# Rescheduling of the sample block's input preparation and of its convolution-state output in the streaming phase

A Trainium2 kernel in Tile, reviewed for correctness before it was run.

## The reference

~~~python
import jax, jax.numpy as jnp
from jax import lax
import numpy as np
D_MODEL = 1024
BATCH = 1
SEQ = 4096
DEPTH = 2
DEC_BATCH = 1
DEC_SEQ = 64
PAST_LEN = 256
CHUNK = 64
N_A = DEPTH // 2
N_B = DEPTH - N_A
D_CONV = D_MODEL
CONV_WIDTH = 31
N_HEADS = 16
N_KV_HEADS = 2
GROUP = N_HEADS // N_KV_HEADS
HEAD_DIM = 64
ATTN_DIM = N_HEADS * HEAD_DIM
KV_DIM = N_KV_HEADS * HEAD_DIM
WINDOW = 128
WINDOW_CHUNKS = WINDOW // CHUNK
EPS = 1e-6
NEG_INF = -1e30
kernel_name = 'streaming_conformer_swa_sink_yoco'
def rmsnorm(x, g):
    xf = x.astype(jnp.float32)
    y = xf * lax.rsqrt(jnp.mean(xf * xf, axis=-1, keepdims=True) + EPS)
    return (y * g.astype(jnp.float32)).astype(x.dtype)
def layernorm(x, g, b):
    xf = x.astype(jnp.float32)
    mu = jnp.mean(xf, axis=-1, keepdims=True)
    xc = xf - mu
    y = xc * lax.rsqrt(jnp.mean(xc * xc, axis=-1, keepdims=True) + EPS)
    return (y * g.astype(jnp.float32) + b.astype(jnp.float32)).astype(x.dtype)
def alibi_slopes():
    h = jnp.arange(1, N_HEADS + 1, dtype=jnp.float32)
    return (2.0 ** (-8.0 * h / N_HEADS)).reshape(N_KV_HEADS, GROUP)
def conformer_conv_layer(x, hist, pre_g, w_in, b_in, w_dw, b_dw, ln_g, ln_b, w_out, b_out, post_g):
    h = rmsnorm(x, pre_g)
    z = h @ w_in + b_in
    a, gl, gate = jnp.split(z, 3, axis=-1)
    u = a * jax.nn.sigmoid(gl)
    u_hist = jnp.concatenate([hist, u], axis=1)
    c = lax.conv_general_dilated(u_hist, w_dw[:, None, :], (1,), 'VALID',
                                 dimension_numbers=('NWC', 'WIO', 'NWC'),
                                 feature_group_count=D_CONV) + b_dw
    c = jax.nn.silu(layernorm(c, ln_g, ln_b)) * jax.nn.silu(gate)
    y = c @ w_out + b_out
    return x + rmsnorm(y, post_g), u_hist[:, -(CONV_WIDTH - 1):]
def sink_alibi_attention(q, k, v, q_pos, k_pos, sinks):
    s = jnp.einsum('bnqkgd,bnskd->bnkgqs', q.astype(jnp.float32) * (HEAD_DIM ** -0.5),
                   k.astype(jnp.float32))
    qp = q_pos[:, :, None]
    kp = k_pos[:, None, :]
    dist = jnp.abs(qp - kp).astype(jnp.float32)
    dchunk = qp // CHUNK - kp // CHUNK
    valid = (kp >= 0) & (dchunk >= 0) & (dchunk <= WINDOW_CHUNKS)
    s = s - alibi_slopes()[None, None, :, :, None, None] * dist[None, :, None, None]
    s = jnp.where(valid[None, :, None, None], s, NEG_INF)
    sink = sinks.astype(jnp.float32).reshape(N_KV_HEADS, GROUP)[None, None, :, :, None, None]
    m = jnp.maximum(jnp.max(s, axis=-1, keepdims=True), sink)
    p = jnp.exp(s - m)
    denom = jnp.sum(p, axis=-1, keepdims=True) + jnp.exp(sink - m)
    o = jnp.einsum('bnkgqs,bnskd->bnqkgd', p / denom, v.astype(jnp.float32))
    return o.astype(q.dtype)
def banded_context(k, v):
    B, T = k.shape[:2]
    nc = T // CHUNK
    pad = WINDOW_CHUNKS * CHUNK
    kp = jnp.pad(k, ((0, 0), (pad, 0), (0, 0), (0, 0))).reshape(B, nc + WINDOW_CHUNKS, CHUNK, N_KV_HEADS, HEAD_DIM)
    vp = jnp.pad(v, ((0, 0), (pad, 0), (0, 0), (0, 0))).reshape(B, nc + WINDOW_CHUNKS, CHUNK, N_KV_HEADS, HEAD_DIM)
    kb = jnp.concatenate([kp[:, j:j + nc] for j in range(WINDOW_CHUNKS + 1)], axis=2)
    vb = jnp.concatenate([vp[:, j:j + nc] for j in range(WINDOW_CHUNKS + 1)], axis=2)
    q_pos = jnp.arange(T, dtype=jnp.int32).reshape(nc, CHUNK)
    k_pos = ((jnp.arange(nc, dtype=jnp.int32)[:, None] - WINDOW_CHUNKS) * CHUNK
             + jnp.arange((WINDOW_CHUNKS + 1) * CHUNK, dtype=jnp.int32)[None, :])
    return kb, vb, q_pos, k_pos
def sample_context(k_all, v_all, n_new):
    L = k_all.shape[1]
    q_pos = (PAST_LEN + jnp.arange(n_new, dtype=jnp.int32))[None, :]
    k_pos = (PAST_LEN + n_new - L + jnp.arange(L, dtype=jnp.int32))[None, :]
    return k_all[:, None], v_all[:, None], q_pos, k_pos
def swa_layer(x, ctx, pre_g, w_in, sinks, w_out, post_g):
    kb, vb, q_pos, k_pos = ctx
    B, T = x.shape[:2]
    h = rmsnorm(x, pre_g)
    z = h @ w_in
    q, gate = jnp.split(z, 2, axis=-1)
    q = q.reshape(B, q_pos.shape[0], q_pos.shape[1], N_KV_HEADS, GROUP, HEAD_DIM)
    o = sink_alibi_attention(q, kb, vb, q_pos, k_pos, sinks).reshape(B, T, ATTN_DIM)
    y = (o * jax.nn.silu(gate)) @ w_out
    return x + rmsnorm(y, post_g)
def setup_inputs(seed: int = 0) -> dict:
    key = jax.random.key(seed)
    ks = jax.random.split(key, 24)
    f32 = jnp.float32
    def nrm(k, shape, scale):
        return jax.random.normal(k, shape, f32) * scale
    rows = min(WINDOW, PAST_LEN)
    return {
        'x_prompt': nrm(ks[0], (BATCH, SEQ, D_MODEL), 1.0),
        'x_sample': nrm(ks[1], (DEC_BATCH, DEC_SEQ, D_MODEL), 1.0),
        'state_conv': nrm(ks[2], (N_A, DEC_BATCH, CONV_WIDTH - 1, D_CONV), 0.5),
        'cache_k': nrm(ks[3], (DEC_BATCH, rows, N_KV_HEADS, HEAD_DIM), 1.0),
        'cache_v': nrm(ks[4], (DEC_BATCH, rows, N_KV_HEADS, HEAD_DIM), 1.0),
        'a_pre_g': 1.0 + nrm(ks[5], (N_A, D_MODEL), 0.05),
        'a_w_in': nrm(ks[6], (N_A, D_MODEL, 3 * D_CONV), D_MODEL ** -0.5),
        'a_b_in': nrm(ks[7], (N_A, 3 * D_CONV), 0.02),
        'a_w_dw': nrm(ks[8], (N_A, CONV_WIDTH, D_CONV), CONV_WIDTH ** -0.5),
        'a_b_dw': nrm(ks[9], (N_A, D_CONV), 0.02),
        'a_ln_g': 1.0 + nrm(ks[10], (N_A, D_CONV), 0.05),
        'a_ln_b': nrm(ks[11], (N_A, D_CONV), 0.02),
        'a_w_out': nrm(ks[12], (N_A, D_CONV, D_MODEL), D_CONV ** -0.5),
        'a_b_out': nrm(ks[13], (N_A, D_MODEL), 0.02),
        'a_post_g': 1.0 + nrm(ks[14], (N_A, D_MODEL), 0.05),
        'kv_g': 1.0 + nrm(ks[15], (D_MODEL,), 0.05),
        'w_kv': nrm(ks[16], (D_MODEL, 2 * KV_DIM), D_MODEL ** -0.5),
        'b_pre_g': 1.0 + nrm(ks[17], (N_B, D_MODEL), 0.05),
        'b_w_in': nrm(ks[18], (N_B, D_MODEL, 2 * ATTN_DIM), D_MODEL ** -0.5),
        'b_sinks': nrm(ks[19], (N_B, N_HEADS), 0.5),
        'b_w_out': nrm(ks[20], (N_B, ATTN_DIM, D_MODEL), ATTN_DIM ** -0.5),
        'b_post_g': 1.0 + nrm(ks[21], (N_B, D_MODEL), 0.05),
    }
def reference(x_prompt, x_sample, state_conv, cache_k, cache_v,
              a_pre_g, a_w_in, a_b_in, a_w_dw, a_b_dw, a_ln_g, a_ln_b, a_w_out, a_b_out, a_post_g,
              kv_g, w_kv, b_pre_g, b_w_in, b_sinks, b_w_out, b_post_g):
    def trunk(x, conv_hist, k_prefix, v_prefix):
        B, T = x.shape[:2]
        new_hist = []
        ctx = None
        k_all = None
        v_all = None
        for layer in range(DEPTH):
            if layer < N_A:
                i = layer
                x, h = conformer_conv_layer(x, conv_hist[i], a_pre_g[i], a_w_in[i], a_b_in[i],
                                            a_w_dw[i], a_b_dw[i], a_ln_g[i], a_ln_b[i],
                                            a_w_out[i], a_b_out[i], a_post_g[i])
                new_hist.append(h)
                if layer == N_A - 1:
                    kv = rmsnorm(x, kv_g) @ w_kv
                    k = kv[..., :KV_DIM].reshape(B, T, N_KV_HEADS, HEAD_DIM)
                    v = kv[..., KV_DIM:].reshape(B, T, N_KV_HEADS, HEAD_DIM)
                    if k_prefix is None:
                        k_all, v_all = k, v
                        ctx = banded_context(k, v)
                    else:
                        k_all = jnp.concatenate([k_prefix.astype(k.dtype), k], axis=1)
                        v_all = jnp.concatenate([v_prefix.astype(v.dtype), v], axis=1)
                        ctx = sample_context(k_all, v_all, T)
            else:
                j = layer - N_A
                x = swa_layer(x, ctx, b_pre_g[j], b_w_in[j], b_sinks[j], b_w_out[j], b_post_g[j])
        return x, jnp.stack(new_hist, axis=0), k_all[:, -WINDOW:], v_all[:, -WINDOW:]
    zero_hist = jnp.zeros((N_A, x_prompt.shape[0], CONV_WIDTH - 1, D_CONV), x_prompt.dtype)
    y_prompt, conv_p, k_p, v_p = trunk(x_prompt, zero_hist, None, None)
    y_sample, conv_s, k_s, v_s = trunk(x_sample, state_conv.astype(x_sample.dtype), cache_k, cache_v)
    return (y_prompt, y_sample, conv_p, conv_s, k_p, v_p, k_s, v_s)
_drawn_inputs = setup_inputs
def setup_inputs(seed=0):
    import zlib
    import numpy as np
    out = dict(_drawn_inputs(seed))
    spreads = {}
    factors = {'a_ln_b': 2.735, 'b_sinks': 3.232}
    for name, (base, spread) in spreads.items():
        noise = np.random.default_rng([zlib.crc32(name.encode()), seed]).standard_normal(out[name].shape)
        drawn = base * np.exp(spread * noise) if base else spread * noise
        out[name] = __import__('jax').numpy.asarray(drawn.astype(out[name].dtype))
    for name, factor in factors.items():
        out[name] = (out[name] * factor).astype(out[name].dtype)
    return out
~~~

## The kernel before

This version deadlocked:

~~~text
DeadlockException: Deadlock detected!
Tile us_1_3157 (needed by I-3158, InstTensorCopy from kernel.py::663) is waiting for a slot of tag 'us' of pool 'tiny' (bufs=1); all of that tag's slots are held by us_0_2810.
Tile early_0_8914 (needed by I-8918, InstDMACopy from kernel.py::291) is waiting for a slot of tag 'w' of pool 'weights' (bufs=13); all of that tag's slots are held by prods_126, w_a_00_79, w_a_01_80, w_a_10_81, w_a_11_82, w_gl_00_83, w_gl_01_84, w_gl_10_85, w_gl_11_86, w_gt_00_87, w_gt_01_88, w_gt_10_89, w_gt_11_90.
Tile x_8_0_2215 (needed by I-2216, InstDMACopy from kernel.py::397) is waiting for a slot of tag 'big' of pool 'wk' (bufs=6); all of that tag's slots are held by hT_1_0_330, hT_1_1_331, hT_1_2_332, hT_1_3_333, x_3_0_2068, x_3_1_2169.
Tile ps_gt_1_5_2367 (needed by I-2368, InstMatmult from kernel.py::164) is waiting for a slot of tag 'mm' of pool 'ps' (bufs=3); all of that tag's slots are held by ps_a_0_7_2310, ps_gl_0_7_2264, ps_gt_1_4_2338.
Tile u_2_2_3433 (needed by I-3434, InstTensorCopy from kernel.py::663) is waiting for a slot of tag 'u' of pool 'pa' (bufs=4); all of that tag's slots are held by u_0_6_2249, u_0_7_2335, u_2_0_2755, u_2_1_3102.
If the tiles on a line above must be live at the same time, raise bufs= for their tag or give some of them another tag.
  line 1593, in kernel: with _tile.TileContext(nc, schedule_with_timeline_sim=True) as tc:
~~~

Parts that the change does not touch are left out, as marked.

~~~python
from collections import deque
from contextlib import ExitStack
import numpy as np
import concourse.bass as bass
import concourse.tile as tile
from concourse import mybir
from concourse.masks import make_identity
from concourse._compat import with_exitstack
F16 = mybir.dt.float16
F32 = mybir.dt.float32
AF = mybir.ActivationFunctionType
ALU = mybir.AluOpType
PSUM = bass.MemoryType.PSUM
DRAM = bass.MemoryType.DRAM
P = 128
D = 1024
KB = D // P
G4 = P // 4
GF = D // 4
W31 = 31
HALO = W31 - 1
CH = 64
NH = 16
HD = 64
WIN = 128
EPS = 1e-6
SX = 16.0
SW = 64.0
SP = SX * SW
SQ = 4.0
SN = 512.0
TA = 512
TB = 256
KH = KB // 2
HN = 512
NSLOT = 13
POOL_TAPS = 11
SPLIT_FIRST = ("ps_gl_0_0", "ps_a_0_0", "ps_gl_1_0", "ps_a_1_0")
END_F = 0.7
SAMP_AT = 2
TC = 2 * TA
HALVES = 2
EARLY = 10
Y_SB = 10
LA_LAST = {36: -6, 39: -5, 43: -4}
LA_TAIL = ((), (-3,), (), (-2,), (), (-1,), (), ())
OA_TAIL = (1, 1, 1, 1, 1, 1, 1, 1)
LA_ORDER = (
# ... lines 49 to 51 left out
EARLY_D = 5.0
TAIL_D = 0.5
TAIL_P = 5.2
EARLY_P = 10.0
PER = 9.7
SHARE = (0.2, 0.1, 0.2, 0.1, 0.2, 0.2)
G_AT = 2
R_DW, R_DWB, R_LG, R_LB, R_BIN, R_HIST = 0, 31, 32, 33, 34, 37
NROW = R_HIST + HALO
# ... lines 61 to 66 left out
):
    nc = tc.nc
    x_p = ins["x_prompt"][0]
    x_s = ins["x_sample"][0]
    y_p, y_s, cv_p, cv_s, ck_p, cvv_p, ck_s, cvv_s = outs
    y_p, y_s = y_p[0], y_s[0]
    SEQ = x_p.shape[0]
    NS = x_s.shape[0]
    NT = SEQ + NS
    cpool = ctx.enter_context(tc.tile_pool(name="const", bufs=1))
    wpool = ctx.enter_context(tc.tile_pool(name="weights", bufs=1))
    dpool = ctx.enter_context(tc.tile_pool(name="scratch", bufs=1, space=DRAM))
    pst = ctx.enter_context(tc.tile_pool(name="ps", bufs=2, space=PSUM))
    def ps_mm(shape, name):
        return pst.tile(shape, F32, tag="mm", name=name, bufs=3)
    pcv, pacc = {}, {}
    def ps_cv(shape, name):
        return pcv["pool"].tile(shape, F32, tag="cv", name=name)
    def ps_s2(shape, name):
        return pst.tile(shape, F32, tag="s2", name=name, bufs=1)
# ... lines 87 to 94 left out
    ident = cpool.tile([P, P], F32, name="ident")
    make_identity(nc, ident)
    neghalf = cpool.tile([P, 1], F32, name="neghalf")
    nc.gpsimd.memset(neghalf, -0.5)
    gsc = cpool.tile([P, 3, KB], F32, name="gsc")
    fold = cpool.tile([P, P], F32, name="fold")
    c_scr = dpool.tile([KB, P, NT], F32, name="c_scr")
    g_scr = dpool.tile([KB, P, NT], F32, name="g_scr")
    u_scr = dpool.tile([KB, P, HALO + CH], F32, name="u_scr")
    x1_scr = dpool.tile([NT, D], F32, name="x1_scr")
    def slot(shape, dt, name):
        return wpool.tile(shape, dt, tag="w", name=name, bufs=NSLOT)
# ... lines 107 to 144 left out
    def rstd_of(pool, ssq, np_, mul, add, name):
        r = pool.tile([P, 1], F32, tag="rr", name=name, bufs=6)
# ... lines 147 to 174 left out
    def transpose_x(xh, n, hi, lo, half, name):
        ps = pst.tile([P, 4, P], F32, tag="tr", name=f"pst_{name}_{half}")
# ... lines 177 to 182 left out
    wk = ctx.enter_context(tc.tile_pool(name="wk", bufs=1))
    tn = ctx.enter_context(tc.tile_pool(name="tiny", bufs=1))
    sm = main_w.enter_context(tc.tile_pool(name="sm", bufs=2))
    ones = sm.tile([P, P], F32, tag="ones", name="ones", bufs=1)
    nc.gpsimd.memset(ones, 1.0 / D)
    pt = sm.tile([P, KB, NROW], F32, tag="pt", name="pt", bufs=1)
    wdw = pt[:, :, R_DW : R_DW + W31]
    def big(shape, dt, name):
        return wk.tile(shape, dt, tag="big", name=name, bufs=6)
    def quad(shape, dt, name):
        return wk.tile(shape, dt, tag="quad", name=name, bufs=8)
    ltiles = [(i * P, P, x_p, i * P) for i in range(SEQ // P)]
    ltiles.append((SEQ, NS, x_s, 0))
    def column_sum(src, n, name):
        s4 = sm.tile([P, 4, P], F32, tag="s4", name=f"s4_{name}", bufs=2)
# ... lines 198 to 201 left out
    L = [dict(t=t) for t in ltiles]
# ... lines 203 to 213 left out
    def ln_mean(ti):
        n = L[ti]["t"][1]
        L[ti]["mu"] = mu = pst.tile([P, 512], F32, tag="tr", name=f"mu_{ti}")
# ... lines 217 to 231 left out
    def ln_var(ti):
# ... lines 233 to 235 left out
        r = sm.tile([P, 1], F32, tag="lnr", name=f"lnr_{ti}")
        nc.vector.tensor_scalar(r[:n], var[:n], scalar1=EPS, scalar2=None, op0=ALU.add)
        nc.gpsimd.tensor_tensor(out=r[:n], in0=r[:n], in1=neghalf[:n], op=ALU.pow)
        L[ti]["dg"] = dg = sm.tile([P, P], F32, tag="dg", name=f"dg_{ti}")
# ... lines 240 to 283 left out
    def pl_tile(tag, name):
        if rowv["early"] is None:
            return rowv["pool"].tile([P, D], F32, tag=tag, name=name)
# ... lines 287 to 316 left out
    def y_add(ti):
        n = L[ti]["t"][1]
        dst = L[ti]["dst"]
        ssq = tn.tile([P, 2], F32, tag="ssqy", name=f"sy_{ti}", bufs=4)
# ... lines 321 to 342 left out
    def y_add_sb(ti):
# ... lines 344 to 349 left out
        ssq = tn.tile([P, 1], F32, tag="ssqy", name=f"sy_{ti}", bufs=4)
# ... lines 351 to 362 left out
    la_fns.update(
        half0=out_half(0), half1=out_half(1),
        yadd=lambda ti: (y_add_sb if ti < Y_SB else y_add)(ti),
        yout=lambda ti: (y_out_sb if ti < Y_SB else y_out)(ti),
    )
    with ExitStack() as ph:
        pa = ph.enter_context(tc.tile_pool(name="pa", bufs=2, reuse_waits="tile"))
        pac = pacc["pool"] = ph.enter_context(tc.tile_pool(name="pac", bufs=1, space=PSUM))
        ba = pa.tile([P, KB], F32, tag="ba", name="ba", bufs=1)
        halo_p = pa.tile([P, KB, HALO], F32, tag="halo_p", name="halo_p", bufs=1)
        halo_s = pt[:, :, R_HIST : R_HIST + HALO]
        sizes = [TA] * (SEQ // TA)
        bl, sb = blocks(sizes)
        bl.append(sb)
        SB = len(bl) - 1
        def in_jobs(b):
            t0, T, xsrc, _, s0, samp = bl[b]
            hT = []
            def alloc():
                if samp:
                    hs = sm.tile([P, 4 * 4, NS], F16, tag="s4", name="hT_s", bufs=2)
# ... lines 384 to 386 left out
            def mk(i):
# ... lines 388 to 390 left out
                def load():
                    if b == 1:
                        tag = ("pacc", "pacc", "cout", "prod")[i]
                        box["x"] = pa.tile([P, TC], F32, tag=tag, name=f"x_{b}_{i}", bufs=1 + (i < 2))
# ... lines 395 to 397 left out
                def norm():
                    ssq = tn.tile([P, 1], F32, tag="ssqx", name=f"ssq_{b}_{i}", bufs=4)
                    junk = pa.tile([P, D], F16, tag="sig", name=f"junk_{b}_{i}")
                    nc.scalar.activation(junk[:n], box["x"][:n], AF.Square, scale=1.0 / SX, accum_out=ssq[:n])
                    box["r"] = rstd_of(tn, ssq[:n], n, 1.0 / D, EPS / (SX * SX), f"r_{b}_{i}")
                def scale():
# ... lines 404 to 406 left out
                    else:
                        nc.scalar.activation(x, x, AF.Copy, scale=box["r"][:n, 0:1])
                def tr(half):
                    def run():
                        if not hT:
                            alloc()
                        transpose_x(box["x"], n, hT[half][:, :, tk], hT[2 + half][:, :, tk], half, f"a{b}_{i}")
                    return run
                return load, norm, (scale, tr(0), tr(1))
            loads, norms, trs = zip(*(mk(i) for i in range((T + P - 1) // P)))
            return hT, loads, norms, trs
        hT, loads, norms, trs = in_jobs(0)
# ... lines 419 to 421 left out
        ps = pst.tile([P, 4, P], F32, tag="tr", name="pst_apg")
# ... lines 423 to 426 left out
        def load_params():
# ... lines 428 to 436 left out
            for half in range(2):
                ps = pst.tile([P, 4, P], F32, tag="tr", name=f"pst_rows_{half}")
# ... lines 439 to 445 left out
            nc.vector.tensor_scalar_mul(wdw, wdw, 1.0 / SP)
            nc.vector.tensor_scalar_mul(halo_s, halo_s, SP)
        def load_gains():
            rows = big([G4, 4 * G4], F32, "gains")
# ... lines 450 to 476 left out
        def state_out(dst, halos):
            st = big([HALO, D], F32, "st_out")
            for half in range(2):
                ps = pst.tile([P, 4, P], F32, tag="tr", name=f"pst_st_{half}")
# ... lines 481 to 493 left out
        LAG = 2
        def conv_jobs(b, j, u, o, T, last):
# ... lines 496 to 499 left out
            def prod(k):
                def run():
                    if k == 0:
# ... lines 503 to 505 left out
                        box["pacc"] = pa.tile([P, TC], F32, tag="pacc", name=f"pacc_{b}_{j}")
                    if k == 0:
                        dst = box["pacc"]
                    else:
                        clock["prod"] += 1
                        z = clock["prod"] % 3
                        dst = prods[:, z] if z < 2 else pa.tile([P, TC], F32, tag="prod", name=f"pr_{b}_{j}_{k}", bufs=1)
# ... lines 513 to 525 left out
            def seed():
                box["acc"] = pac.tile([P, TC], F32, tag="acc", name=f"acc_{b}_{j}")
# ... lines 528 to 539 left out
            def join():
                clock["pacc"] -= 1
                clock["u"] -= last
                out = pa.tile([P, TC], F32, tag="cout", name=f"c_{b}_{j}", bufs=1)
# ... lines 544 to 551 left out
        def conv_s_steps(half):
            box = {}
            ks = slice(4 * half, 4 * half + 4)
            def load():
                us = box["us"] = sm.tile([P, 4, HALO + CH], F32, tag="s4", name=f"us_{half}", bufs=2)
                nc.sync.dma_start(out=us, in_=u_scr[ks].rearrange("k p t -> p k t"))
                box["acc"] = ps_s2([P, 4, CH], f"acc_s{half}")
            def tap(k):
                def run():
                    pr = sm.tile([P, 4, CH], F32, tag="s4", name=f"prs_{half}_{k}", bufs=2)
# ... lines 562 to 582 left out
                credit[key] -= cost
            credit[key] = min(credit[key], 3.0)
        def force():
            cost, run, box = dq[0]
            if box is not None and box.get("ready") is None:
                pq.popleft()[1]()
            else:
                dq.popleft()
                run()
        def gate_slot(b, hT, j):
            t0, T = bl[b][:2]
            ps = proj(hT, w_gt, j * P, T, f"ps_gt_{b}_{j}")
            sg = pa.tile([P, TA], F32, tag="sig", name=f"sg_{b}_{j}")
            nc.scalar.activation(
                sg[:, :T], ps, AF.Silu, scale=1.0 / SP, bias=pt[:, j, R_BIN + 2 : R_BIN + 3]
            )
            nc.sync.dma_start(out=g_scr[j, :, t0 : t0 + T], in_=sg[:, :T])
        hT1, loads1, norms1, trs1 = in_jobs(1)
        def prep(norm, steps):
            norm()
            for fn in steps:
                fn()
        loads[1]()
        gl0 = fetch_wa(w_gl, D, 0, 128)
        loads[2]()
        a0 = fetch_wa(w_a, 0, 0, 128)
        prep(norms[0], trs[0])
        gl0()
        prep(norms[1], trs[1])
        loads[3]()
        prep(norms[2], trs[2])
        a0()
        prep(norms[3], trs[3])
        gl1 = fetch_wa(w_gl, D, 128, 128)
        load_params()
        a1 = fetch_wa(w_a, 0, 128, 128)
        gl1()
        a1()
        for i in range(4):
            loads1[i]()
        for i in range(4):
            prep(norms1[i], trs1[i])
        wjobs = {}
        for g in range(4):
            wjobs.setdefault(6 * g + 1, []).append(lambda g=g: load_wa(w_gt, 2 * D, 256 * g, 256))
            if g < 3:
                wjobs.setdefault(12 * g + 7, []).append(lambda g=g: load_wa(w_gl, D, 256 * (g + 1), 256))
                wjobs.setdefault(12 * g + 8, []).append(lambda g=g: load_wa(w_a, 0, 256 * (g + 1), 256))
        def order(p):
            out = []
            if not p:
                out = [(k, 0, j) for j in range(2) for k in ("gl", "a")] + [("gt", 0, j) for j in range(2)]
                out += [(k, 1, j) for j in range(2) for k in ("gl", "a")] + [("gt", 0, j) for j in range(2, 4)]
            for j in range(0 if p else 2, KB - 2):
                A, B = [("gl", 0, j), ("a", 0, j)], [("gl", 1, j), ("a", 1, j)]
                h = j // 4
                gts = [("gt", h, 2 * (j % 4) + z) for z in range(2)]
                out += A + gts + B if p and not h else A + B + gts
            out += [(k, 0, j) for j in range(KB - 2, KB) for k in ("gl", "a")] + [("gt", 1, j) for j in range(4, 6)]
            out += [(k, 1, j) for j in range(KB - 2, KB) for k in ("gl", "a")] + [("gt", 1, j) for j in range(6, 8)]
            return out
        SLOT = 24 * 0.2158
        tail = []
        sjobs = deque()
        def glu_slot(b, hT, j):
            t0, T, _, _, _, samp = bl[b]
            halo = halo_s if samp else halo_p
            ps = proj(hT, w_a, j * P, T, f"ps_a_{b}_{j}")
            o = HALO
            if samp:
                u = tn.tile([P, HALO + CH], F32, tag="us", name=f"us_{j}")
            elif b % 2 == 0:
                while clock["u"] >= 4:
                    force()
                clock["u"] += 1
                u = ubox[j] = pa.tile([P, HALO + TC], F32, tag="u", name=f"u_{b}_{j}", bufs=4)
            else:
                u = ubox[j]
                o += TA
            if o == HALO:
                nc.scalar.copy(u[:, :HALO], halo[:, j, :])
            nc.vector.scalar_tensor_tensor(
                out=u[:, o : o + T],
                in0=ps,
                scalar=ba[:, j : j + 1],
                in1=sigs[b][:, :T],
                op0=ALU.add,
                op1=ALU.mult,
            )
            if samp:
                nc.scalar.copy(halo[:, j, :], u[:, CH:])
                nc.sync.dma_start(out=u_scr[j], in_=u)
            elif b % 2:
                nc.scalar.copy(halo[:, j, :], u[:, TC:])
                if b == 1 and j < HALVES:
                    conv_jobs(0, j, u, TA, TA, True)
                else:
                    conv_jobs(b // 2, j, u, 0, TC, True)
            elif b == 0 and j < HALVES:
                conv_jobs(0, j, u, 0, TA, False)
        def sig_slot(b, hT, j):
            T = bl[b][1]
            ps = proj(hT, w_gl, j * P, T, f"ps_gl_{b}_{j}")
            sig = sigs[b] = pa.tile([P, TA], F32, tag="sig", name=f"sig_{b}_{j}")
            nc.scalar.activation(
                sig[:, :T], ps, AF.Sigmoid, scale=1.0 / SP, bias=pt[:, j, R_BIN + 1 : R_BIN + 2]
            )
        sigs, ubox = {}, {}
        NP = SB // 2
        sets = {0: hT, 1: hT1}
        late_prep = []
        for p in range(NP):
            sched = {}
            if late_prep:
                for z, fn in zip((0, 0, 1, 1), late_prep):
                    sched.setdefault(z, []).append(fn)
                late_prep = []
            if p + 1 < NP:
                a_, b_ = in_jobs(2 * p + 2), in_jobs(2 * p + 3)
                sets[2 * p + 2], sets[2 * p + 3] = a_[0], b_[0]
                for i in range(4):
                    for z, fn in zip((10, 13, 15, 16, 16), (a_[1][i], a_[2][i]) + a_[3][i]):
                        sched.setdefault(z + 6 * i, []).append(fn)
                for i, z in enumerate((33, 35, 43, 45)):
                    sched.setdefault(z, []).append(b_[1][i])
                for i, z in enumerate((36, 37, 45, 46)):
                    sched.setdefault(z, []).append(b_[2][i])
                for i, z in enumerate((40, 41, 46, 47)):
                    for fn in b_[3][i][:1]:
                        sched.setdefault(z, []).append(fn)
                for i, z in enumerate((42, 43)):
                    for fn in b_[3][i][1:]:
                        sched.setdefault(z, []).append(fn)
                late_prep = [*b_[3][2][1:], *b_[3][3][1:]]
            if p == 0:
                hTs, l, nm, tr = in_jobs(SB)
                for z, fn in zip((36, 37, 38, 38, 38), (l[0], nm[0]) + tr[0]):
                    sched.setdefault(z, []).append(fn)
            if p == 1:
                load_gains()
            for m, (kind, half, j) in enumerate(order(p)):
                b = 2 * p + half
                both = b == SAMP_AT
                if p == 0:
                    for fn in wjobs.get(m, []):
                        fn()
                late = kind == "gt" and b == SB - 1
                if late:
                    tail.append((b, sets[b], j))
                elif kind == "gl":
                    sig_slot(b, sets[b], j)
                elif kind == "a":
                    glu_slot(b, sets[b], j)
                    if both:
                        sig_slot(SB, hTs, j)
                        glu_slot(SB, hTs, j)
                else:
                    gate_slot(b, sets[b], j)
                    if both:
                        gate_slot(SB, hTs, j)
                for fn in sched.get(m, []):
                    fn()
                if p + 1 == NP and m in LA_LAST:
                    la_iter(LA_LAST[m], la_fns)
                if not late:
                    clock["slot"] += 1
                    pump(pq, "p", SLOT)
                    pump(dq, "d", SLOT - (0.8 if kind == "a" else 0.2))
                if sjobs and not late:
                    sjobs.popleft()()
            if p == SAMP_AT // 2:
                state_out(cv_s[0, 0], halo_s)
                sjobs.extend(conv_s_steps(0) + conv_s_steps(1))
        state_out(cv_p[0, 0], halo_p)
        while sjobs:
            sjobs.popleft()()
        w_oa = Weight("w_oa")
        oaj = deque((c0, k0) for c0 in (0, 512) for k0 in range(0, KB, 2))
        def w_oa_job():
            c0, k0 = oaj.popleft()
            st = big([P, 2, 512], F32, "wst")
            split_weight(w_oa, ins["a_w_out"][0], st, [k0, k0 + 1], c0, 512, c0, None)
        ec = [slot([P, 2, D], F32, f"early_{z}") for z in range(4)]
        load_rows(ec[0][:, 0, :], ec[0][:, 1, :])
        rowv["early"] = ec
        for q_, args in enumerate(tail):
            for ti in LA_TAIL[q_] if q_ < len(LA_TAIL) else ():
                la_iter(ti, la_fns)
            for _ in range(OA_TAIL[q_] if q_ < len(OA_TAIL) else 0):
                if oaj:
                    w_oa_job()
            gate_slot(*args)
            clock["slot"] += 1
            pump(pq, "p", TAIL_P)
            pump(dq, "d", TAIL_D)
        while oaj:
            w_oa_job()
        for ti in range(EARLY):
            la_iter(ti, la_fns)
            clock["slot"] += 2
            pump(pq, "p", EARLY_P)
            pump(dq, "d", EARLY_D)
        pump(pq, "p", 1e9)
        clock["slot"] += LAG
        pump(dq, "d", 1e9)
    pcv["pool"] = ctx.enter_context(tc.tile_pool(name="pcv", bufs=2, space=PSUM))
    bb, sb = blocks([TB] * (SEQ // TB))
    bb.append(sb)
    nb = len(bb)
    h_scr = dpool.tile([nb, 4, P, KB * TB], F16, name="h_scr")
    q_scr = dpool.tile([nb, 2, 2, P, 2, 4, P], F16, name="q_scr")
    k_scr = dpool.tile([2, P, SEQ], F16, name="k_scr")
    v_scr = dpool.tile([SEQ, 2, P], F16, name="v_scr")
    wg_scr = dpool.tile([2, P, 2, KH, HN], F16, name="wg_scr")
    wob_scr = dpool.tile([4, P, 2, KH, HN], F16, name="wob_scr")
    k_scs = dpool.tile([2, P, WIN + CH], F16, name="k_scs")
    v_scs = dpool.tile([WIN + CH, 2, P], F16, name="v_scs")
    fv = fold.rearrange("p (g c) -> p g c", g=4)
    iv = ident.rearrange("p (g c) -> p g c", g=4)
    nc.gpsimd.tensor_tensor(out=fv[:, 0:2], in0=iv[:, 0:2], in1=iv[:, 2:4], op=ALU.add)
    nc.gpsimd.tensor_tensor(out=fv[:, 0], in0=fv[:, 0], in1=fv[:, 1], op=ALU.add)
    nc.gpsimd.tensor_scalar(fv[:, 0], fv[:, 0], scalar1=1.0 / D, scalar2=None, op0=ALU.mult)
    for g in range(1, 4):
        nc.gpsimd.tensor_copy(fv[:, g], fv[:, 0])
    gq = cpool.tile([P, 4, KB], F32, name="gq")
    for j in range(4):
        nc.gpsimd.tensor_scalar(gq[:, j], gsc[:, 2], scalar1=2.0**j, scalar2=None, op0=ALU.mult)
    OPS = ("A11", "S1", "S2", "A12", "S3", "A22", "S4")
    def queued():
        es = ExitStack()
        for e in (nc.scalar, nc.vector, nc.gpsimd):
            seen = (x for x in reversed(nc.cur_bb.bb.instructions) if x.engine == e.engine)
            es.enter_context(tc.issue_after(next(seen)))
        return es
    def strassen_chunk(pool, dst, names, base, i, hc):
        HC = HN // 2
        box = {}
        def load():
            box["st"] = st = pool.tile([P, 2, 2, HC], F32, tag="st", name="wst", bufs=1)
            src = ins["b_w_in"][0].rearrange("(g h kb c) n -> g c h kb n", g=4, h=2, c=G4)
            for g in range(4):
                for h in range(2):
                    s2 = src[g, :, h, i, base : base + D].rearrange("c (m n) -> c m n", m=2)
                    nc.sync.dma_start(
                        out=st[g * G4 : g * G4 + G4, h], in_=s2[:, :, hc * HC : hc * HC + HC]
                    )
        def comp():
            st = box["st"]
            for h in range(2):
                k = KH * h + i
                if base:
                    nc.scalar.activation(st[:, h], st[:, h], AF.Copy, scale=gsc[:, 2, k : k + 1])
                    continue
                for m in range(HC // P):
                    j = hc * (HC // P) + m
                    w = st[:, h, :, m * P : m * P + P]
                    nc.scalar.activation(w, w, AF.Copy, scale=gq[:, j, k : k + 1])
            v = dict(A11=st[:, 0, 0], A12=st[:, 1, 0], A21=st[:, 0, 1], A22=st[:, 1, 1])
            def comb(name, a, b, op):
                v[name] = pool.tile([P, HC], F32, tag="sw", name=f"sw_{name}", bufs=2)
                nc.gpsimd.tensor_tensor(out=v[name], in0=v[a], in1=v[b], op=op)
            def put(name):
                if name in names:
                    o = dst[name][:, :, i, hc * HC : hc * HC + HC]
                else:
                    o = pool.tile([P, 2, HC], F16, tag="wo", name=f"wo_{name}", bufs=1)
                nc.scalar.copy(o[:, 0], v[name])
                nc.vector.tensor_tensor(out=o[:, 1], in0=v[name], in1=o[:, 0], op=ALU.subtract)
                if name not in names:
                    nc.sync.dma_start(out=wg_scr[OPS.index(name) - 5, :, :, i, hc * HC : hc * HC + HC], in_=o)
            put("A11")
            put("A12")
            put("A22")
            comb("S1", "A21", "A22", ALU.add)
            put("S1")
            comb("S2", "S1", "A11", ALU.subtract)
            put("S2")
            comb("S3", "A11", "A21", ALU.subtract)
            put("S3")
            comb("S4", "A12", "S2", ALU.subtract)
            put("S4")
        return load, comp
    def sprod(ps, w, rhs, first, last):
        for j in range(KH):
            for kb in range(KH):
                for wz, rz in ((0, 0), (0, 1), (1, 0)):
                    nc.tensor.matmul(
                        ps[:, j, :], w[:, wz, kb, j * P : j * P + P], rhs(rz, kb),
                        start=first and j + kb + wz + rz == 0,
                        stop=last and j == KH - 1 and kb == KH - 1 and wz == 1,
                        skip_group_check=True,
                    )
    def strassen(w, h, t, tmp, out, nm):
        def bl(kh, th):
            return lambda z, kb: h[z][:, KH * kh + kb, th * P : th * P + P]
        def tl(x):
            return lambda z, kb: t[z][:, x, kb, :]
        X = {}
        def cp(name, src):
            X[name] = tmp(f"{name}_{nm}", name)
            nc.scalar.copy(X[name], src)
        def p1():
            X["X"] = ps_mm([P, KH, P], f"sx_{nm}")
            sprod(X["X"], w["A11"], bl(0, 0), True, False)
            cp("P1", X["X"])
        def p5():
            X["Z"] = ps_cz([P, KH, P], f"sz_{nm}")
            sprod(X["Z"], w["S1"], tl(0), True, False)
        def p6():
            sprod(X["X"], w["S2"], tl(1), False, False)
            cp("U2", X["X"])
        def p2():
            X["W"] = ps_mm([P, KH, P], f"sw_{nm}")
            sprod(X["W"], w["A12"], bl(1, 0), True, True)
            out(0, 0, X["W"], X["P1"])
# ... lines 898 to 920 left out
    def prep_x1(b, xs):
# ... lines 922 to 925 left out
        for i in range((T + P - 1) // P):
            n = min(P, T - i * P)
            box = xs[i]
            def norm(i=i, n=n, box=box):
                x, nj = box["x"], n // G4
                ssq = tn.tile([P, 4], F32, tag="ssqx4", name=f"ssqx_{b}_{i}")
# ... lines 932 to 936 left out
                tot = pst.tile([P, 4, P], F32, tag="tr", name=f"tot_{b}_{i}")
                nc.tensor.matmul(tot[:, 0, :nj], fold, ssq[:, :nj], start=True, stop=True)
                r = box["r"] = tn.tile([P, 4], F32, tag="rr4", name=f"rx_{b}_{i}")
# ... lines 940 to 945 left out
            def tr(half, i=i, n=n, box=box):
# ... lines 947 to 949 left out
                ps = pst.tile([P, 2, GF], F32, tag="tr", name=f"pst_b{b}_{i}_{half}")
# ... lines 951 to 960 left out
                nc.vector.tensor_tensor(out=hT[1][:, :, tk], in0=xt, in1=hT[0][:, :, tk], op=ALU.subtract)
            steps += [norm, lambda tr=tr: tr(0), lambda tr=tr: tr(1)]
        def xv(i, kh):
            x = xs[i]["x"].rearrange("p j f -> p (j f)").rearrange("p (h k t) -> p h k t", h=2, k=KB)
# ... lines 965 to 1027 left out
    def proj_qkv(b, ht, pool):
# ... lines 1029 to 1031 left out
        def put_k(src, n, scale, dst, name):
            o = pool.tile([P, 2, TB], F16, tag="ko", name=name, bufs=1)
# ... lines 1034 to 1038 left out
        def put_v(src, n, scale, dst, name):
            o = pool.tile([P, 2, P], F16, tag="vo", name=name)
# ... lines 1041 to 1045 left out
        def k_job():
            if samp:
                ck = big([P, D], F32, "cache_k")
                nc.sync.dma_start(out=ck[:, :P], in_=ins["cache_k"][0].rearrange("t k d -> t (k d)"))
                psk = pst.tile([P, 4, P], F32, tag="tr", name="ps_ck")
# ... lines 1051 to 1076 left out
        def put_q(kv, th, src):
            n = min(P, T)
            if kv not in zq:
                zq[kv] = [pool.tile([P, 2, 4, P], F16, tag="qo", name=f"q{z}_{b}_{kv}", bufs=4) for z in range(2)]
# ... lines 1081 to 1093 left out
        if samp:
            def q_half(half):
                ps = ps_mm([P, KH, CH], f"psqs_{half}")
                samp_half(wq, hT, tT, half, ps)
                put_q(half, 0, ps)
            return [k_job, lambda: v_job(0), lambda: q_half(0), lambda: q_half(1)]
        def out(nh, th, ps, add):
            src = ps
# ... lines 1102 to 1105 left out
        q = strassen(wq, hT, tT, tmp, out, f"q{b}")
        return [q[0], q[1], k_job, q[2], q[3], q[4], lambda: v_job(0), q[5], lambda: v_job(1), q[6]]
    hts = {}
    with ExitStack() as ph:
        pl = ph.enter_context(tc.tile_pool(name="pl", bufs=2, reuse_waits="tile"))
        load_rows(
            pl.tile([P, D], F32, tag="bo", name="bo", bufs=1), pl.tile([P, D], F32, tag="pga", name="pga", bufs=1)
# ... lines 1113 to 1117 left out
        def kv_chunk(k0):
            box = {}
            def load():
                st = pl.tile([P, 4, 2 * P], F32, tag="st", name="wst", bufs=1)
                box["f"] = split_weight(
                    w_kv, ins["w_kv"], st, list(range(k0, k0 + 4)), 0, 256, 0, 1, now=False, quads=True
                )
            return load, lambda: box["f"]()
        wjobs.extend(kv_chunk(k0) for k0 in (0, 4))
        wjobs.extend(strassen_chunk(pl, wq, OPS, 0, i, hc) for i in range(KH) for hc in range(2))
# ... lines 1128 to 1149 left out
    stp = ctx.enter_context(tc.tile_pool(name="stp", bufs=1))
    CT = {}
    HT = {}
# ... lines 1153 to 1171 left out
    def gate_jobs(b):
        t0, T, _, _, _, samp = bb[b]
        gts = CT.setdefault(b, {})["gts"] = {}
        h, t = HT[b]
        def put(nh, i, src, n):
# ... lines 1177 to 1181 left out
        if samp:
            def g_half(half):
                ps = ps_mm([P, KH, CH], f"psgs_{half}")
                samp_half(wg, h, t, half, ps)
                put(half, 0, ps, CH)
            return [(2.8, lambda: g_half(0)), (2.8, lambda: g_half(1))]
        def out(nh, th, ps, add):
            src = ps
# ... lines 1190 to 1192 left out
            put(nh, th, src, P)
        jobs = [(2.75, fn) for fn in strassen(wg, h, t, tmp, out, f"g{b}")]
        if b + 1 < nb:
            jobs.append((0.0, lambda: gate_load(b + 1)))
        return jobs
    def tmp(name, tag):
        return stp.tile([P, KH, P], F32, tag=tag, name=name)
    bias = stp.tile([P, 3 * CH], F32, tag="bias", name="bias", bufs=1)
    nc.sync.dma_start(out=bias, in_=ins["alibi"])
    sk = stp.tile([P, 2, 4], F32, tag="sk", name="sk", bufs=1)
# ... lines 1203 to 1205 left out
    nsk = stp.tile([P, 2, 4], F32, tag="nsk", name="nsk", bufs=1)
    unsc = stp.tile([P, 2, 4], F32, tag="unsc", name="unsc", bufs=1)
# ... lines 1208 to 1211 left out
    def load_v(key, src, n):
        v = vt[key] = stp.tile([P, 3, 2, P], F16, tag="v", name=f"v_{key}", bufs=4)
# ... lines 1214 to 1219 left out
    def load_att(b):
# ... lines 1221 to 1227 left out
        for kv in range(2):
            raw = stp.tile([P, 2, 2, 4, P], F16, tag="qraw", name=f"qraw_{b}_{kv}", bufs=1)
# ... lines 1230 to 1243 left out
        ks = stp.tile([P, 2, 2, P + TB], F16, tag="ks", name=f"ks_{b}", bufs=2)
# ... lines 1245 to 1256 left out
        else:
            for i in range(T // P):
                load_v((b, i), v_scr[t0 + i * P : t0 + i * P + P], P)
        CT.setdefault(b, {}).update(qs=qs, ks=ks)
    with ExitStack() as ph:
        p3 = ph.enter_context(tc.tile_pool(name="p3", bufs=2, reuse_waits="tile"))
# ... lines 1263 to 1266 left out
        def put_w_ob(g, k):
            box = {}
            def load():
                box["st"] = st = p3.tile([P, HN], F32, tag="wos", name=f"wob_{g}_{k}", bufs=1)
                nc.sync.dma_start(out=st, in_=wob_v[:, k, g * HN : g * HN + HN])
            def comp():
                w = p3.tile([P, 2, HN], F16, tag="wow", name=f"wobs_{g}_{k}", bufs=1)
# ... lines 1274 to 1313 left out
        wg.update((z, slot([P, 2, KH, HN], F16, f"w_g{z}")) for z in OPS[5:])
        for z, nm in enumerate(OPS[5:]):
            nc.sync.dma_start(out=wg[nm], in_=wg_scr[z])
    w_ob = Weight("w_ob")
    with ExitStack() as ph:
        pb = ph.enter_context(tc.tile_pool(name="pb", bufs=2, reuse_waits="tile"))
        U, OG = {}, {}
        pgb = pb.tile([P, D], F32, tag="pgb", name="pgb", bufs=1)
        nc.sync.dma_start(out=pgb, in_=ins["b_post_g"][0].partition_broadcast(P))
        nc.vector.tensor_scalar_mul(pgb, pgb, 1.0 / SP)
        def att_scores(b, i, kv):
# ... lines 1325 to 1329 left out
            first = (not samp) and t0 + i * P == 0
            nm = f"{b}_{i}_{kv}"
            pbuf = pb.tile([P, 4, 6 * CH], F32, tag="p", name=f"p_{nm}")
            mx = pb.tile([P, 2, 4], F32, tag="mx", name=f"mx_{nm}")
            lo_of = [0, 0]
            if first:
                lo_of = [2 * CH, CH]
            u = U[b, i, kv] = dict(n=n, npar=npar, first=first, samp=samp, nm=nm, pbuf=pbuf, a=slice(0, npar))
            def score(par, t2):
                lo = lo_of[par]
                nk = 3 * CH - lo
                k0 = i * P + par * CH + lo
                ps = ps_cv([P, 2, 3 * CH], f"sc_{nm}_{par}_{t2}")
                for tt in range(2):
                    t = 2 * t2 + tt
# ... lines 1345 to 1360 left out
            def stats():
                st = u["st"] = pb.tile([P, 5, 2, 4], F32, tag="st", name=f"st_{nm}")
# ... lines 1363 to 1379 left out
                nc.gpsimd.tensor_scalar(st[:, 4, a], st[:, 4, a], scalar1=1.0 / SN, scalar2=None, op0=ALU.mult)
            steps = [lambda p_=p_, t2=t2: score(p_, t2) for p_ in range(npar) for t2 in range(2)]
            return steps, stats
        def att_probs(b, i, kv):
            u = U[b, i, kv]
            n, npar, first, samp, nm, pbuf, st, a = (
                u[z] for z in ("n", "npar", "first", "samp", "nm", "pbuf", "st", "a")
            )
            nc.vector.reciprocal(st[:, 4, a], st[:, 4, a])
# ... lines 1389 to 1404 left out
            for kind, c0, w, _ in kinds:
                ps = pst.tile([P, 4, P], F32, tag="tr", name=f"ptr_{nm}_{kind}")
                for t in range(4):
                    nc.tensor.transpose(ps[:w, t, :], pbuf[:, t, c0 : c0 + w], ident)
                pT = pb.tile([P, 2, 4, P], F16, tag="pT", name=f"pT_{nm}_{kind}", bufs=3)
# ... lines 1410 to 1419 left out
        def att_values(b, i, kv):
            u = U[b, i, kv]
            npar, first, samp, nm, pts = (u[z] for z in ("npar", "first", "samp", "nm", "pts"))
            prev = vt.get((b, i - 1)) if (i > 0 or samp) else vt.get((b - 1, 1))
            cur = vt[(b, i)]
            po = ps_s2([P, 4, P], f"pv_{nm}")
            vs = slice(kv * HD, kv * HD + HD)
            for par in reversed(range(npar)):
# ... lines 1428 to 1457 left out
        def y_jobs(b, i):
# ... lines 1459 to 1461 left out
            def half(h):
                ogT = OG[b, i]
                if h == 0:
                    box["x"] = x = big([P, D], F32, f"x1r_{b}_{i}")
                    nc.sync.dma_start(out=x[:n], in_=x1_scr[t0 + i * P : t0 + i * P + n, :])
                    box["ssq"] = tn.tile([P, 2], F32, tag="ssqy", name=f"ssqy_{b}_{i}", bufs=4)
# ... lines 1468 to 1497 left out
                nc.sync.dma_start(out=ydst[s0 + i * P : s0 + i * P + n, :], in_=x[:n])
            return [(5.2, lambda: half(0)), (5.2, lambda: half(1))]
        for c0 in (0, 512):
            for dst, src in ((ck_s, "cache_k"), (cvv_s, "cache_v")):
# ... lines 1502 to 1505 left out
        def filler(us):
            bal["c"] += us
            while fill and bal["c"] > 0:
                cost, _, fn = fill.popleft()
                fn()
                bal["c"] -= cost
            bal["c"] = min(bal["c"], 0.0)
        def force(key):
            while any(k == key for _, k, _ in fill):
                _, _, fn = fill.popleft()
                fn()
        units = [(b, i, kv) for b in range(nb) for i in range((bb[b][1] + P - 1) // P) for kv in range(2)]
        sc, stats = att_scores(*units[0])
        for fn in sc:
            fn()
        stats()
        for _, fn in gate_jobs(0):
            fn()
        for k in range(2):
            for g in range(2):
                nc.sync.dma_start(out=w_ob.t[k][g], in_=wob_scr[2 * k + g])
        for k, (b, i, kv) in enumerate(units):
# ... lines 1528 to 1530 left out
            if ui == 0 and b + 1 < nb:
                load_att(b + 1)
                fill.extend((c, (b + 1, "g"), fn) for c, fn in gate_jobs(b + 1))
            per = PER
            if b >= nb - 2:
# ... lines 1536 to 1558 left out
            if kv == 1:
                yj = [(c, (b, "y"), fn) for c, fn in y_jobs(b, i)]
                fill.extend(yj)
        while fill:
            fill.popleft()[2]()
_INS = [
# ... lines 1565 to 1568 left out
def kernel(**inputs):
# ... lines 1570 to 1581 left out
    for name in _INS:
        a = np.ascontiguousarray(inputs[name])
        arrays[f"in_{name}"] = a
        args[name] = nc.dram_tensor(f"in_{name}", a.shape, _mybir.dt.from_np(a.dtype), kind="ExternalInput").ap()
# ... lines 1586 to 1588 left out
    args["alibi"] = nc.dram_tensor("alibi", arrays["alibi"].shape, F32, kind="ExternalInput").ap()
    outs = [
        nc.dram_tensor(f"out_{i}", s, F32, kind="ExternalOutput").ap() for i, s in enumerate(shapes)
# ... lines 1592 to 1597 left out
~~~

## The change

The sample block rides along with prompt block 2, so its 64 rows are loaded, normalised and transposed during the first pair of prompt blocks, and its convolution state is written out after the second pair. The change moves the preparation earlier, between the last row tile of block 2 and the first of block 3. It also moves the state output a few slots into the next pair, after the late transposes of block 5. Both moves are meant to keep the six `big` slots from being overcommitted, without adding SBUF.

~~~diff
--- before.py
+++ after.py
@@ -715,12 +715,14 @@
                         sched.setdefault(z, []).append(fn)
                 late_prep = [*b_[3][2][1:], *b_[3][3][1:]]
             if p == 0:
                 hTs, l, nm, tr = in_jobs(SB)
-                for z, fn in zip((36, 37, 38, 38, 38), (l[0], nm[0]) + tr[0]):
+                for z, fn in zip((29, 30, 32, 32, 32), (l[0], nm[0]) + tr[0]):
                     sched.setdefault(z, []).append(fn)
             if p == 1:
                 load_gains()
+            if p == SAMP_AT // 2 + 1:
+                sched.setdefault(3, []).append(lambda: state_out(cv_s[0, 0], halo_s))
             for m, (kind, half, j) in enumerate(order(p)):
                 b = 2 * p + half
                 both = b == SAMP_AT
                 if p == 0:
@@ -750,9 +752,8 @@
                     pump(dq, "d", SLOT - (0.8 if kind == "a" else 0.2))
                 if sjobs and not late:
                     sjobs.popleft()()
             if p == SAMP_AT // 2:
-                state_out(cv_s[0, 0], halo_s)
                 sjobs.extend(conv_s_steps(0) + conv_s_steps(1))
         state_out(cv_p[0, 0], halo_p)
         while sjobs:
             sjobs.popleft()()
~~~

## The check

The check is the build for the chip, then a run in the instruction-level simulator with its race detector on. The run must end, and the outputs must be finite and agree with the reference within bounds. The ways it can end:

A. it passes
B. a data race: two accesses to the same memory (SBUF, PSUM or DRAM) that nothing orders, a PSUM bank conflict among them
C. a semaphore race: a wait that different increments can meet, or an increment or clear that is not ordered with a wait and can change what the wait sees
D. deadlock or hang: instructions wait on each other for ever, whether the build finds the cycle, the simulator stops, or the run times out
E. NaN or inf turns up in an output or on the way
F. wrong values: finite, but they differ from the reference by more than the check allows
G. a read of memory that was never written or still holds another tile's data, or an access out of bounds
H. the build refuses the kernel: no space, an operand or instruction that the hardware rules do not allow, or a check of the builder such as low-precision accumulation
I. the chip stops the program with an error

## The review, before the run

The main risk is slot deadlock. If every allocation in code order finds a slot whose previous tile has no later accessor, the schedule always advances, because tiles of one tag keep code order.

**Why the old version stuck.** `order(0)` has 48 entries. At m=36 `big` held hT_1 (four), x_3_0 (m=33) and x_3_1 (m=35), and x_8_0 needed a seventh. `junk_8_0` (m=37, tag `sig`) then stood ahead of sig_0_7 (m=38). ps_gl_0_7, ps_a_0_7 and ps_gt_1_4 filled `mm`, while x_3_0 frees only after its transposes at m=42.

**`big` in p=0 now.**
- The x_2_i loads fall at 10, 16, 22 and 28; their transposes fall at 16, 22, 28 and 34.
- At m=28 the transposes of x_2_2 precede the load of x_2_3 in the list.
- x_8_0 at m=29 makes 4 + x_2_3 + x_8_0 = 6. Its scale and transposes run at m=32.
- x_3_0 at 33 takes that slot. x_3_1 at 35 follows x_2_3, freed at 34. x_3_2 at 43 follows x_3_0, and x_3_3 at 45 follows x_3_1.

**Least trusted place: weight staging at m=31 and 32.** `wjobs` runs `load_wa(w_gl, ...)` at 12·2+7=31 and `load_wa(w_a, ...)` at 32, ahead of that slot's `sched` work. Its staging tag is not shown. If it is `big`, the request at m=31 is a seventh in code order.
- That would not close a cycle. x_8_0 frees through norm, scale and two transposes. These need the `sig`, `rr`, `ssqx`, `tr` and `s4` tags and nothing from the new weight columns.
- Columns 768..1023 are first used for j=6 at m=36. `junk_2_3` (31) and the transposes of x_2_3 (34) are also independent of the staging.
- Ready work may pass the blocked staging, so it would be a delay.

**`sig`, two slots.** At m=30 sig_0_5 is live and `junk_8_0` takes the other slot. `junk_2_3` comes at 31 after the glu, and sig_1_5 at 32. Safe.

**`s4`, two slots.** `hT_s` is now held from p=0 m=32 to p=1 m=39, the last sample projection. No visible user of `s4` lies in between. The `us_{half}` and `prs` tiles start in p=2; with each product consumed in its own step they need two slots. With about 32 steps per half, they finish near p=3 m=15, before `LA_LAST`, from 36 on, brings the column sums.

**`state_out` of the sample.** At the end of p=1, if hT_4 is in `big` like hT_1, it held four slots and x_5_2 and x_5_3 the other two. x_5_2 and x_5_3 free only at m=0 and 1 of p=2, so the old call also lacked a slot. At p=2 m=3 there are two free. `st_out` is finished in code order before x_6_0 at m=10. `SAMP_AT // 2 + 1` is 2, below NP=4, so the callback runs exactly once.

**Data.** `halo_s` is last written by `nc.scalar.copy(halo[:, j, :], u[:, CH:])` for j=7 at p=1 m=39. Nothing visible rewrites it before m=3, and `pt` stays allocated. u[:, 64:94] is 30 columns, the required state. The sample convolution reads `u_scr`, so the moved output does not affect it. The lambda captures no loop variable.

**Closed in a line each.**
- `zip` pairs five slots with load, norm, scale and two transposes, in order.
- `us` (one buffer) is finished inside each `glu_slot`.
- `u` is guarded by `while clock["u"] >= 4: force()`.
- PSUM stays at mm 3 + tr 2 + s2 1 + acc 2 = 8 banks.
- Shapes, dtypes and arithmetic are untouched, and Tile derives the semaphores for the moved calls.

The remaining doubt is hidden code: the sample path has not run to the end in this arrangement, so another tag could be overcommitted later.

Chances: A 0.70, B 0.03, C 0.01, D 0.15, E 0.02, F 0.05, G 0.02, H 0.01, I 0.01.

Forecast: A

## The result

The version passed the check. It also gave the right result on a Trainium2 chip.

## Why

**What the earlier try decides.** The version before deadlocked, and its report names the `big` holders: `hT_1_0` to `hT_1_3`, `x_3_0` and `x_3_1`, with `x_8_0` waiting. In pair 0, `order(0)` has 48 entries. The old list loaded `x_8_0` at m=36, ran its norm at 37 and its scale and transposes at 38. `x_3_0` and `x_3_1` were loaded at 33 and 35, before the waiter, and transposed at 42 and 43, after it.

Code order alone does not make a cycle, because ready work may pass. Tag order closes it.
- `transpose_x` takes its PSUM tile with `tag="tr"`. The `x_8_0` tiles of m=38 must be first written before the `x_3_0` tiles of m=42. So `x_8_0` waited for `x_3_0` to release, and the transposes that release `x_3_0` waited behind those of `x_8_0`. The transposes of `x_3_1` (m=43) stood behind them in the same way.
- `junk_8_0` (m=37, tag `sig`) stood ahead of `sig_0_7` (m=38). `ps_gl_0_7` and `ps_a_0_7` could not drain, nor could `ps_gt_1_4` (m=40), whose `sg` tile follows in `sig`. With `mm` full, `ps_gt_1_5` (m=41) waited. The later projections of block 1, the last readers of `hT_1`, stood behind it.

All six slots were therefore shut. The other lines of the report fit as later work held up behind this.

**Why the new places hold.** The load is at m=29, the norm at 30, the scale and transposes at 32.
- At m=28 the `sched` list runs the transposes of `x_2_2`, then the load of `x_2_3`. That leaves 4 + 1 slots held, and `x_8_0` takes the sixth.
- `x_3_0` (33) can take the slot of `x_8_0`, last used at 32. `x_3_1` (35) can take that of `x_2_3`, last used at 34. Each waits only on earlier code.
- In `tr`, the tiles of m=32 now come after `x_8_0` has its slot, so they hold nobody up in a ring.
- `hT_s` sits in `s4` (two slots) from m=32 to pair 1, m=39. No visible code takes `s4` in between.

**The state output.** `halo_s` gets its last visible write from `nc.scalar.copy(halo[:, j, :], u[:, CH:])` for j=7 at pair 1, m=39. The output at pair 2, m=3 therefore reads the same 30 columns as before. By then the late transposes of block 5 at m=0 and 1 are earlier in code order, so `x_5_2` and `x_5_3` can free their slots. `SAMP_AT // 2 + 1` is 2 and NP is 4, so it runs once.

**What a small slip would do (not run).** A load of `x_8_0` at m=35 would be appended behind that of `x_3_1` and meet the same six holders. With its transposes still before 42, the same ring closes. Leaving the state output at the end of pair 1 could close a similar ring if the `hT` set of block 4 lies in `big`. `st_out` would wait for `x_5_2` or `x_5_3`, while its two `tr` tiles stood ahead of their transposes.

**Not settled.** The earlier try stopped over `x_8_0`, and no run shows one move without the other. So the need for the second move is not proved. The lines that choose the tags of the `hT` sets and of the weight staging are left out. If the staging at m=31 and 32 uses `big`, it would wait for `x_8_0`, and the code shown closes no ring. The pass shows that whatever tag it has works.

## On a chip

A simulator pass is not a run on silicon, where, for example, the Trainium skill ("VectorE: DVE Perf Modes") reports a same-engine read-after-write without a semaphore as read stale in the cases measured on trn2. Here the reported chip result was also right. Nothing shown says how many chip runs that rests on.

## The review in hindsight

The forecast was right. The deciding step was the trip-by-trip count: "At m=28 the transposes of x_2_2 precede the load of x_2_3 in the list" and "x_8_0 at m=29 makes 4 + x_2_3 + x_8_0 = 6". It also took the risky staging at m=31 and 32 under the worst assumption and found a delay, not a ring.

One reasoning gap is real. The account of the old deadlock names `sig` and `mm`, then says "x_3_0 frees only after its transposes at m=42". It does not say why those transposes could not pass, since they use neither tag. The answer is visible in `transpose_x`: `tag="tr"`, with the tiles of `x_8_0` at m=38 ahead.

"so the old call also lacked a slot" rightly carries the `if` in front of it, about where `hT_4` lies, since that code is left out. A full pool would also need the `tr` order to become a deadlock. The gap does not change the forecast.

## What to carry to other kernels

When a load is moved between slots of a software schedule, list the holders of its tag at the new place, in code order, and find the last use of each. A waiter is dangerous when the holder's last use lies later in the code and that use needs a tile of some other tag in which the waiter's own work stands first. So check every tag on the path from load to release, the PSUM transpose tag and scratch tags included, not only the tag named in the deadlock report.
